# A change to a kernel

A Trainium2 kernel in Tile. Each change is traced through the code before it is run; then its result is given, and at the end why.

## The inputs

From the reference program:

~~~python
D_MODEL = 1024
BATCH = 1
SEQ = 256
DEPTH = 2
CHUNK = 64
Q_BLOCK = 128
N_MEM = 256
EPS = 1e-6
F32 = jnp.float32
GLA_HEADS = 4
GLA_DK = 32
GLA_DV = 64
GLA_GATE_RANK = 16
GLA_GATE_TAU = 16.0
GLA_QK = GLA_HEADS * GLA_DK
GLA_V = GLA_HEADS * GLA_DV
S5_GROUPS = 16
S5_GROUP_CH = 16
S5_STATE = 64
S5_WIDTH = S5_GROUPS * S5_GROUP_CH
S5_DT_MIN = 1e-3
S5_DT_MAX = 1e-1
FOX_HEADS = 8
FOX_DH = 64
FOX_W = FOX_HEADS * FOX_DH
XA_HEADS = 4
XA_DH = D_MODEL // XA_HEADS
D_FF = 2816
N_BRANCH = 3
IN_SIZES = (GLA_QK, GLA_QK, GLA_V, GLA_V, GLA_GATE_RANK, S5_WIDTH, FOX_W, FOX_W, FOX_W, FOX_HEADS, N_BRANCH * D_MODEL)
D_IN = GLA_QK + GLA_QK + GLA_V + GLA_V + GLA_GATE_RANK + S5_WIDTH + 3 * FOX_W + FOX_HEADS + N_BRANCH * D_MODEL
kernel_name = 'hybrid_gla_s5_fox_macaron_sandwich'
~~~

The reference program's inputs, by name, type and shape:

~~~text
x: float32 [1, 256, 1024]
mem: float32 [1, 256, 1024]
ffn1_pre_g: float32 [2, 1024]
ffn1_w_gu: float32 [2, 1024, 5632]
ffn1_w_down: float32 [2, 2816, 1024]
ffn1_post_g: float32 [2, 1024]
mix_pre_g: float32 [2, 1024]
w_in: float32 [2, 1024, 5656]
gla_gate_w: float32 [2, 16, 128]
gla_gate_b: float32 [2, 128]
gla_norm_g: float32 [2, 256]
w_gla_up: float32 [2, 256, 1024]
s5_a_re: float32 [2, 16, 64]
s5_a_im: float32 [2, 16, 64]
s5_log_dt: float32 [2, 16]
s5_b_re: float32 [2, 16, 64, 16]
s5_b_im: float32 [2, 16, 64, 16]
s5_c_re: float32 [2, 16, 16, 64]
s5_c_im: float32 [2, 16, 16, 64]
s5_d: float32 [2, 256]
s5_glu_w: float32 [2, 256, 256]
s5_glu_b: float32 [2, 256]
w_s5_up: float32 [2, 256, 1024]
fox_f_b: float32 [2, 8]
w_fox_up: float32 [2, 512, 1024]
w_mix_out: float32 [2, 1024, 1024]
mix_post_g: float32 [2, 1024]
xa_pre_g: float32 [2, 1024]
xa_mem_g: float32 [2, 1024]
xa_w_q: float32 [2, 1024, 1024]
xa_w_kv: float32 [2, 1024, 2048]
xa_w_o: float32 [2, 1024, 1024]
xa_post_g: float32 [2, 1024]
ffn2_pre_g: float32 [2, 1024]
ffn2_w_gu: float32 [2, 1024, 5632]
ffn2_w_down: float32 [2, 2816, 1024]
ffn2_post_g: float32 [2, 1024]
~~~

## The kernel

This version passes the check below. Parts that the changes do not touch are left out, as marked.

~~~python
import math
from contextlib import ExitStack
import concourse.bass as bass
import concourse.tile as tile
from concourse import mybir
from concourse._compat import with_exitstack
F32 = mybir.dt.float32
F32R = mybir.dt.float32r
BF16 = mybir.dt.bfloat16
I32 = mybir.dt.int32
AF = mybir.ActivationFunctionType
ALU = mybir.AluOpType
AX = mybir.AxisListType
PSUM = bass.MemoryType.PSUM
L, D, SEQ, NMEM, DFF = 2, 1024, 256, 256, 2816
# ... lines 16 to 20 left out
TWO_PI_B = float.fromhex("0x1.fb4p-10")
TWO_PI_C = 2.0 * math.pi - TWO_PI_A - TWO_PI_B
ROUND = 12582912.0
E_F32 = 2.7182817459106445
E_REL = math.log(math.e / E_F32)
PI_IN = 3.1415925
WB = 7
WF = 5
HALF = 1024
WARM = 12
TAIL = 5
C_ID, C_FM, C_P2, C_END = 0, 128, 512, 520
PASSES = ((0, 0), (0, 1), (1, 0))
def full(t):
    return t if isinstance(t, bass.AP) else t[:]
def halves(ap):
    return [ap[:, n * 512:(n + 1) * 512] for n in range(2)]
def two(ap):
    return full(ap).rearrange("p (a b) -> p a b", a=2)
class Trunk:
    def __init__(self, ctx, tc, a):
        self.tc, self.nc, self.a = tc, tc.nc, a
        nc = self.nc
        self.per = ctx.enter_context(tc.tile_pool(name="per", bufs=1))
        self.wp = ctx.enter_context(tc.tile_pool(name="wp", bufs=WB, reuse_waits="tile"))
        self.mm = ctx.enter_context(tc.tile_pool(name="mm", bufs=4, space=PSUM))
        self.pa = ctx.enter_context(tc.tile_pool(name="pa", bufs=1, space=PSUM))
        self.dr = ctx.enter_context(tc.tile_pool(name="dr", bufs=2, space=bass.MemoryType.DRAM))
        self.tasks, self.credit, self.eager = [], 0.0, False
        per = self.per
        self.x = per.tile([128, 2, D], F32, name="x")
        self.cst = per.tile([128, C_END], F32, name="cst")
        self.mhalf = per.tile([128, 8], F32, name="mhalf")
        self.ebase = per.tile([128, 8], F32, name="ebase")
        self.er = per.tile([128, 8, 64], F32, name="er")
        self.ei = per.tile([128, 8, 64], F32, name="ei")
        self.rho = per.tile([128, 8, 64], F32, name="rho")
        self.col = per.tile([128, 40], F32, name="col")
        self.ident = self.cst[:, C_ID:C_ID + 128]
        self.fmask = self.cst[:, C_FM:C_FM + 384]
        self.pow2 = self.cst[:, C_P2:C_P2 + 8]
    def make_plan(self, depth):
        a = self.a
        self.plan = []
        def add(ap, n=2048):
            for c in range(0, n, HALF):
                self.plan.append(ap[:, c:min(c + HALF, n)])
# ... lines 68 to 117 left out
    def fetch(self, upto):
        while self.n_dma < min(upto, len(self.plan)):
            src = self.plan[self.n_dma]
            wf = self.wp.tile([128, HALF], F32, tag="wf", name="wf", bufs=WF)
# ... lines 122 to 125 left out
    def split_next(self, eng=None):
# ... lines 127 to 131 left out
        wf, n = self.raw.pop(i)
# ... lines 133 to 140 left out
    def ahead(self, lag=1):
        while self.n_split < min(len(self.plan), self.n_free + WB - lag):
            self.split_next()
    def take(self):
        while self.n_split <= self.n_take:
            self.split_next()
        self.n_take += 1
        return self.ready.pop(self.n_take - 1)
    def free(self, n=1):
        self.n_free += n
    def start(self, gen, first=False):
        t = [gen, 0]
        self.tasks.insert(0 if first else len(self.tasks), t)
        return t
    def run_tasks(self, share=1.0):
        self.credit += share
        if self.credit < 1.0:
            return
        self.credit -= 1.0
        for t in list(self.tasks):
            t[1] -= 1
            if t[1] <= 0:
                try:
                    t[1] = next(t[0]) or 1
                except StopIteration:
                    self.tasks.remove(t)
    def finish(self, t):
        if t in self.tasks:
            for _ in t[0]:
                pass
            self.tasks.remove(t)
    def tick(self):
        if not self.eager:
            self.ahead()
        self.rest()
    def rest(self, share=1.0):
        self.run_tasks(share)
        if self.eager:
            self.ahead()
    def split(self, h, lo, src, eng=None, vector=False):
# ... lines 181 to 183 left out
        else:
            self.nc.scalar.copy(h, src)
# ... lines 186 to 194 left out
    def gain(self, src):
        g = self.per.tile([128, D], F32, tag="gain", name="gain", bufs=2)
        self.nc.sync.dma_start(g, src.partition_broadcast(128))
        return g
    def gains(self, *names):
        yield 4
        self.gp, *gn = [self.gain(src) for src in names]
        self.gn = gn[0] if gn else None
    def bank(self):
        return self.mm.tile([128, 512], F32, tag="mm", name="mm")
    def pbank(self, i):
        return self.pa.tile([128, 512], F32, tag=f"pa{i}", name="pa")
    def xt(self):
        h = self.per.tile([128, KT, 256], F32R, tag="xth", name="xth")
        lo = self.per.tile([128, KT, 256], F32R, tag="xtl", name="xtl")
        return h, lo
    def proj_cols(self, xt):
        xh, xl = xt
        ps = self.bank()
        for n in range(2):
            h, lo = self.take()
            for k in range(4):
                kk = 4 * n + k
                for i in range(2):
                    w = slice(k * 256 + i * 128, k * 256 + i * 128 + 128)
# ... lines 220 to 224 left out
        if not self.eager:
            self.ahead()
        return ps
    def proj_rows(self, xt):
        xh, xl = xt
        ps = [self.bank(), self.bank()]
        for n in range(4):
            h, lo = self.take()
            for k in range(2):
                kk = 2 * n + k
                c = slice(k * 512, (k + 1) * 512)
                for t in range(2):
                    tk = slice(t * 128, (t + 1) * 128)
# ... lines 238 to 243 left out
    def head(self, width):
        w = [self.take() for _ in range(4)]
        ps = [self.bank(), self.bank()]
        kc = HALF // width
        def go(t, xt, *hooks):
            tk = slice(t * 128, (t + 1) * 128)
            c = 0
            for g in range(2):
                order = ((0, 0), (0, 1), (1, 0), (0, 2), (1, 2), (1, 1)) if g == 0 else (
                    (0, 0), (1, 0), (0, 1), (1, 1), (0, 2), (1, 2))
                for m, (i, n) in enumerate(order):
                    a, b = PASSES[n]
                    for k in range(kc):
                        kk = ((2 * g + i) * kc + k) % KT
                        out = ps[t] if width == 512 else ps[g][:, t * 256:(t + 1) * 256]
                        first = m == 0 and k == 0 and (g == 0 or width == 256)
                        last = m == 5 and k == kc - 1 and (g == 1 or width == 256)
                        for at, hook in hooks:
                            if c == at:
                                hook()
                        c += width // 256
                        self.nc.tensor.matmul(out, lhsT=xt[b][:, kk, tk], rhs=w[2 * g + i][a][:, k * width:(k + 1) * width],
                                              start=first, stop=last)
        return ps, go
    def acc_banks(self):
        return [[self.pbank(2 * t + n) for n in range(2)] for t in range(2)]
# ... lines 270 to 292 left out
    def work(self):
        return self.per.tile([128, D], F32, tag="nw", name="nw", bufs=2)
# ... lines 295 to 322 left out
        V = self.nc.vector
# ... lines 324 to 326 left out
        V.tensor_tensor(o[0], i[0], gg[0], op=ALU.mult)
        ss.append(self.sumsq(i[1], 1))
        r = self.rstd(ss, EPS)
        V.tensor_tensor(o[1], i[1], gg[1], op=ALU.mult)
# ... lines 331 to 340 left out
    def pre3(self, t, q, ps, xt, vector=False):
# ... lines 342 to 346 left out
    def boundary(self, banks, tail, half, width=None, fill=None):
# ... lines 348 to 357 left out
        xt = self.xt()
        st = {}
# ... lines 360 to 408 left out
    def first(self, g, width):
        V = self.nc.vector
        xt = self.xt()
# ... lines 412 to 433 left out
    def ffn(self, xt, ps, pool, extra=None):
        nc = self.nc
        hs = [None] * NFT
        def split_h(j, src):
            hh = pool.tile([128, 256], F32R, tag="hh", name="hh", bufs=6)
            hl = pool.tile([128, 256], F32R, tag="hl", name="hl", bufs=6)
            self.split(hh, hl, src)
            hs[j] = (hh, hl)
        def act(gate, up, n):
            sil = pool.tile([128, n], F32, tag=f"sil{n}", name="sil", bufs=2)
            nc.scalar.activation(sil, gate, AF.Silu)
            h = pool.tile([128, n], F32, tag=f"h{n}", name="h", bufs=2)
            nc.vector.tensor_tensor(h, sil, up, op=ALU.mult)
            return h
        def first_tiles():
            for j, p in enumerate(ps):
                h = [act(p[:, t * 256:t * 256 + 128], p[:, t * 256 + 128:t * 256 + 256], 128) for t in range(2)]
                yield 2
                pt = self.bank()
                for t in range(2):
                    nc.tensor.transpose(pt[:, t * 128:(t + 1) * 128], h[t], self.ident)
                split_h(j, pt[:, 0:256])
        self.start(first_tiles())
        acc = None
        q = 0
        for j in range(2, NFT):
            p = self.proj_cols(xt)
            split_h(j, act(p[:, 0:256], p[:, 256:512], 256))
            self.run_tasks()
            if extra is not None and j == 3:
                self.start(extra())
            if j >= 4 and j % 2 == 0:
                if acc is None:
                    acc = self.acc_banks()
                n = min(2 * q + 2, NFT - TAIL)
                self.rows_step(acc, hs[2 * q:n], 2 * q, NFT)
                q += 1
        return acc, self.tail(acc, hs[n:], n, NFT)
    def s5_setup(self, l, pool):
        nc, a = self.nc, self.a
        V, G, S, T = nc.vector, nc.gpsimd, nc.scalar, nc.tensor
# ... lines 475 to 487 left out
        def exp1(x):
            e, c = t8(), t8()
            G.tensor_tensor(e, self.ebase, x, op=ALU.pow)
# ... lines 491 to 503 left out
        tt(ang, th[:].unsqueeze(1).to_broadcast([128, 8, 8]),
           self.pow2.unsqueeze(2).to_broadcast([128, 8, 8]), ALU.mult)
# ... lines 506 to 515 left out
        S.activation(sh, r, AF.Sin, scale=0.5)
# ... lines 517 to 533 left out
        V.tensor_copy(self.rho, mg4[:].unsqueeze(2).to_broadcast([128, 8, 64]))
# ... lines 535 to 551 left out
        zrb = zr[:].unsqueeze(2).to_broadcast([128, 8, 32])
        zib = zi[:].unsqueeze(2).to_broadcast([128, 8, 32])
# ... lines 554 to 560 left out
        def times(x, k, m):
            return x.unsqueeze(2).to_broadcast([128, 8, m, 32]), k.rearrange("p k j -> p j k").unsqueeze(
                3).to_broadcast([128, 8, m, 32])
# ... lines 564 to 566 left out
        for i in range(2):
            S.copy(wa[:, i, :, 3], bt[:, i])
# ... lines 569 to 572 left out
        m2 = self.m2 = self.per.tile([128, 2, 8, 128], F32, tag="m2", name="m2")
        m3 = self.m3 = self.per.tile([128, 2, 8, 4, 32], F32, tag="m3", name="m3")
        m1 = self.m1 = self.per.tile([128, 8, 4, 32], F32, tag="m1", name="m1")
        for i in range(2):
# ... lines 577 to 579 left out
            for q in range(2):
                ps = self.bank()
                for j in range(4):
                    T.transpose(ps[:, j * 128:(j + 1) * 128], wa[:, i, 4 * q + j].rearrange("p k h -> p (k h)"), self.ident)
                S.copy(m2[:, i, 4 * q:4 * q + 4], ps[:].rearrange("p (a b) -> p a b", a=4))
                yield
        hk = pool.tile([128, 8, 4, 32], F32, tag="hk", name="hk")[0:32]
        G.memset(m1, 0.0)
        for q in range(2):
            ps = self.bank()
            for j in range(4):
                for i in range(2):
                    T.matmul(ps[0:32, j * 128:(j + 1) * 128], lhsT=cz[:, i, 4 * q + j],
# ... lines 593 to 596 left out
        tt(dd, self.ident[0:32, 0:32].unsqueeze(1).to_broadcast([32, 8, 32]),
           col[0:32, 32:40].unsqueeze(2).to_broadcast([32, 8, 32]), ALU.mult)
        tt(hk[:, :, 3], hk[:, :, 3], dd, ALU.add)
        for s in range(4):
            S.copy(m1[32 * s:32 * s + 32, :, 0:4 - s], hk[:, :, s:4])
# ... lines 602 to 605 left out
        for k in range(6):
            m = 1 << k
            cb = cs[:, k + 2, :].unsqueeze(2).to_broadcast([128, 8, m])
            sb = sn[:, k + 2, :].unsqueeze(2).to_broadcast([128, 8, m])
            lo, hi = slice(0, m), slice(m, 2 * m)
# ... lines 611 to 619 left out
    def gla_gates(self, l, psm, com, pool):
        nc, a, col = self.nc, self.a, self.col
        V, S = nc.vector, nc.scalar
        def tl(shape, name):
            return pool.tile(shape, F32, tag=name, name=name)
        z, gd = self.gz, tl([128, 256], "dg")[0:16]
        S.copy(gd, psm[0:16, 0:256])
        S.activation(z[32:40, 256:512], psm[32:40, 0:256], AF.Identity, bias=col[32:40, 5:6])
        yield
        pz = self.pbank(0)
        nc.tensor.matmul(pz[:, 0:256], lhsT=self.gw, rhs=gd, start=True, stop=True)
        S.activation(z[:, 0:256], pz[:, 0:256], AF.Identity, bias=col[:, 4:5])
        zz = self.per.tile([128, D], F32, tag="gain", name="zz", bufs=2)
        ze, zu, zl = zz[:, 0:512], zz[:, 512:1024], tl([128, 512], "zl")
        self.zeu = ze, zu
        S.activation(ze, z, AF.Abs)
        S.activation(ze, ze, AF.Exp, scale=-1.0)
        V.tensor_scalar(z, z, 0.0, None, op0=ALU.min)
        yield
        V.tensor_scalar(zu, ze, 1.0, None, op0=ALU.add)
# ... lines 640 to 642 left out
        V.tensor_tensor(z, z, zl, op=ALU.subtract)
        V.tensor_tensor(z, z, zu, op=ALU.add)
        g = tl([128, 256], "g")
        V.tensor_tensor_scan(g, self.scan0, z[:, 0:256], 0.0, op0=ALU.mult, op1=ALU.add)
        yield
        self.fc = com.tile([128, 256], F32, tag="fc", name="fc")
        V.tensor_tensor_scan(self.fc[32:40], self.scan0[32:40, 1:2].to_broadcast([8, 256]), z[32:40, 256:512], 0.0,
                             op0=ALU.mult, op1=ALU.add)
        eg, ieg, dg = tl([128, 256], "eg"), tl([128, 256], "ieg"), tl([128, 256], "dg")
        S.activation(eg, g, AF.Exp, scale=1.0 / 16.0)
        S.activation(ieg, g, AF.Exp, scale=-1.0 / 16.0)
        g3 = g[:].rearrange("p (c i) -> p c i", c=4)
        V.tensor_tensor(dg[:].rearrange("p (c i) -> p c i", c=4), g3[:, :, 63:64].to_broadcast([128, 4, 64]), g3,
                        op=ALU.subtract)
        S.activation(dg, dg, AF.Exp, scale=1.0 / 16.0)
        self.ge = (eg, ieg, dg)
    def gla(self, l, psm, vg, sgg, ggain, com, pool):
# ... lines 660 to 681 stand in the diff
        kdt = tl([128, 512], "zl")[:, 0:256].rearrange("p (a b) -> p a b", a=2)
        S.copy(kdt, two(pkt[:, 0:256]))
        yield
# ... lines 685 to 696 stand in the diff
        st = tl([128, 3, 64], "st")
        pds = [self.pbank(0), self.pbank(1)]
        for c in range(3):
            r = slice(64 * (c % 2), 64 * (c % 2) + 64)
            for h in range(4):
                T.matmul(pds[c % 2][32 * h:32 * h + 32, (c // 2) * 64:(c // 2) * 64 + 64],
                         lhsT=kdt[r, c // 2, 32 * h:32 * h + 32], rhs=vg[r, c // 2, h * 64:h * 64 + 64],
                         start=True, stop=True)
        V.tensor_copy(st[:, 0], pds[0][:, 0:64])
# ... lines 706 to 735 stand in the diff
            for k in range(2):
                T.transpose(pot[:, k * 256 + t * 128:k * 256 + t * 128 + 128],
                            on[:, t * 256 + k * 128:t * 256 + k * 128 + 128], ident)
        goh = com.tile([128, 2, 256], F32R, tag="goh", name="goh")
# ... lines 740 to 769 stand in the diff
        V.memset(xs[:, :, :, 0:1], 0.0)
        z4 = [z[:, i].rearrange("p (j c) -> p j c", j=8)[:, :, 0:63] for i in range(2)]
# ... lines 772 to 777 stand in the diff
        yield
        tt(x4[1], z4[0], e4[1], ALU.mult)
        tt(w4, z4[1], e4[0], ALU.mult)
        tt(x4[1], x4[1], w4, ALU.add)
        yield 2
        for j in range(8):
            for i in range(2):
                T.matmul(py[:, j * 64:(j + 1) * 64], lhsT=m3[:, i, j].rearrange("p k h -> p (k h)"), rhs=xs[:, i, j],
                         start=False, stop=j == 7 and i == 1)
        yu, y2 = z[:, 0], z[:, 1]
        S.activation(y2, py, AF.Square)
        yield
        V.tensor_scalar(y2, y2, 0.044715, 1.0, op0=ALU.mult, op1=ALU.add)
        tt(y2, y2, py, ALU.mult)
        S.activation(w, y2, AF.Tanh, scale=math.sqrt(2.0 / math.pi))
        yield
        V.scalar_tensor_tensor(yu, w, 1.0, py, op0=ALU.add, op1=ALU.mult)
        yv = com.tile([128, 4, 2, 64], F32, tag="suh", name="yv")
        yd = self.dr.tile([128, 512], F32, tag="yd", name="yd")
        nc.sync.dma_start(yd, yu)
        yd = yd[:].rearrange("(e g) (r n) -> e r g n", e=4, r=4)
        for t in range(4):
# ... lines 800 to 806 stand in the diff
                         rhs=yv[:, k], start=(k == 0), stop=(k == 1))
        for c in range(2):
            S.activation(y2[:, c * 256:(c + 1) * 256], pg[:, c * 256:(c + 1) * 256], AF.Tanh, scale=0.25,
                         bias=self.hb[:, c:c + 1])
        yield
        for k in range(2):
# ... lines 813 to 820 stand in the diff
            S.activation(oh[:, k], src[:, k], AF.Copy, scale=0.25)
            V.scalar_tensor_tensor(ol[:, k], src[:, k], 0.25, oh[:, k].bitcast(F32), op0=ALU.mult, op1=ALU.subtract)
        self.s5_out = (soh, sol, 2)
    def fox_tiles(self, q, pool):
        nc, a = self.nc, self.a
        fq = pool.tile([128, 4, 256], F32, tag="fq", name="fq")
        fk = pool.tile([128, 4, 256], F32, tag="fk", name="fk")
        nc.sync.dma_start(fq[64:128], a["onehot"][0:64, 4 * q:4 * q + 4])
        nc.sync.dma_start(fk[64:128], a["onehot"][64:128, 4 * q:4 * q + 4])
        return fq, fk
    def fox_proj(self, fqk, xt):
        S, V = self.nc.scalar, self.nc.vector
        fcb = self.fc[32:40].unsqueeze(1).to_broadcast([8, 4, 256])
        for dst, sc in zip(fqk, (-0.125, 1.0)):
            ps = two(self.proj_cols(xt))
            for hh in range(2):
                S.activation(dst[0:64, hh:hh + 3:2], ps[64 * hh:64 * hh + 64], AF.Copy, scale=sc)
            if sc == 1.0:
                V.tensor_copy(dst[64:72], fcb)
            else:
                V.tensor_scalar(dst[96:104], fcb, -1.0, None, op0=ALU.mult)
            self.rest()
    def fox(self, q, fqk, fv, out, pool):
        nc = self.nc
        V, S, T = nc.vector, nc.scalar, nc.tensor
        fq, fk = fqk
        spans = ((0, slice(0, 128)), (1, slice(128, 384)))
        lms, pts = {}, {}
        def tl(shape, name):
            return pool.tile(shape, F32, tag=name, name=name, bufs=2)
        def logits(i):
            lg = self.pbank(0)
            T.matmul(lg[:, 0:128], lhsT=fq[:, i, 0:128], rhs=fk[:, i, 0:128], start=True, stop=True)
            T.matmul(lg[:, 128:384], lhsT=fq[:, i, 128:256], rhs=fk[:, i], start=True, stop=True)
            lm, nm, sm = tl([128, 512], "lm")[:, 0:384], tl([128, 2], "nm"), tl([128, 2], "sm")
# ... lines 856 to 863 left out
                V.tensor_scalar(lm[:, c], lm[:, c], sm[:, b:b + 1], None, op0=ALU.mult)
        def turn(i):
            lm, _ = lms.pop(i)
            pt = self.pbank(1)
            for n in range(3):
                T.transpose(pt[:, n * 128:(n + 1) * 128], lm[:, n * 128:(n + 1) * 128], self.ident)
            pts[i] = tl([128, 512], "ptn")[:, 0:384]
            S.copy(pts[i], pt[:, 0:384])
# ... lines 872 to 878 stand in the diff
            T.matmul(o[:, 0:256], lhsT=fv[:, 0, c], rhs=p[:, 0:256], start=True, stop=False)
            T.matmul(o[:, 128:256], lhsT=fv[:, 1, c], rhs=p[:, 256:384], start=False, stop=True)
            if i % 2:
                hp = (4 * q + i) // 2
                self.split_ps(out[0][:, hp], out[1][:, hp], pf[0][:, 0:256])
        for s in range(7):
            if s >= 3:
# ... lines 886 to 888 left out
            if s < 4:
                logits(s)
                self.n_logits = s + 1
# ... lines 892 to 894 left out
    def s5_load(self, l, psu, com):
        nc, a = self.nc, self.a
        su = com.tile([128, 4, 2, 64], F32, tag="suh", name="su")
        for q in range(2):
            nc.scalar.copy(su[:, :, q], psu[:, q * 256:(q + 1) * 256].rearrange("p (c s) -> p s c", s=4))
        self.u4 = com.tile([128, 8, 64], F32, tag="sul", name="u4")
# ... lines 901 to 905 left out
        self.glw = com.tile([128, 2, 256], F32, tag="glw", name="glw")
        nc.sync.dma_start(self.glw, a["s5_glu"][l])
        self.hb = com.tile([128, 2], F32, tag="hb", name="hb")
        nc.vector.tensor_scalar(self.hb, self.col[:, 2:4], 0.5, None, op0=ALU.mult)
    def mixer(self, l, xt, pvr, com):
        tc, nc = self.tc, self.nc
        V, S, G = nc.vector, nc.scalar, nc.gpsimd
        fox = tuple(com.tile([128, 4, 256], F32R, tag=n, name=n) for n in ("foh", "fol"))
        fx = self.fox_tiles(0, com)
        with tc.tile_pool(name=f"gla_{l}", bufs=1, reuse_waits="tile") as gp:
            ggain = gp.tile([128, 256], F32, tag="ggain", name="ggain")
            nc.sync.dma_start(ggain, self.a["gla_norm_g"][l].partition_broadcast(128))
            self.scan0 = gp.tile([128, 256], F32, tag="scan0", name="scan0")
# ... lines 919 to 931 stand in the diff
            for k in range(KT):
                w = slice(k * 64, (k + 1) * 64)
                self.mm3(psm[0:64, 0:256], (wh[:, w], wl[:, w]), (xh[:, k, :], xl[:, k, :]), k == 0, k == KT - 1)
            self.free()
            gla = self.start(self.gla(l, psm, vg, sgg, ggain, com, gp))
            self.run_tasks()
            self.ahead()
            for t in range(2):
                S.copy(vg[:, t], pvr[t][:, 0:256])
                sg = gp.tile([128, 256], F32, tag="g", name="sg")
                S.activation(sg, pvr[t][:, 256:512], AF.Tanh, scale=0.5)
                V.scalar_tensor_tensor(sgg[:, t], sg, 1.0, pvr[t][:, 256:512], op0=ALU.add, op1=ALU.mult)
            self.eager = True
            pqk = self.proj_cols(xt)
            qs = gp.tile([128, 256], F32, tag="qs", name="qs")
            ks = gp.tile([128, 256], F32, tag="ks", name="ks")
            S.activation(qs, pqk[:, 0:256], AF.Copy, scale=32.0 ** -0.5)
            S.copy(ks, pqk[:, 256:512])
            self.qk = qs, ks
# ... lines 951 to 956 stand in the diff
            pv = self.proj_rows(xt)
            for t in range(2):
                S.copy(fv[:, t], pv[t])
            self.rest()
# ... lines 961 to 990 stand in the diff
        gt = pool.tile([128, 512], F32, tag="gt", name="gt", bufs=2)
        self.nc.scalar.activation(gt, ps, AF.Tanh, scale=0.5)
        self.rest()
        return gt
    def up(self, branch, ahead=True):
        oh, ol, nk = branch
        w = self.take()
        pu = self.bank()
        for i in range(2):
            for k in range(nk):
                s = slice((i * nk + k) * 128, (i * nk + k + 1) * 128)
# ... lines 1002 to 1007 left out
    def merge2(self, b, c0, gts, branch, acc):
        V = self.nc.vector
        for c, gt in zip((c0, c0 + 1), gts):
            pu = self.up(branch)
            if b == 0:
                V.scalar_tensor_tensor(acc[:, c], gt, 1.0, pu, op0=ALU.add, op1=ALU.mult)
            else:
                V.scalar_tensor_tensor(gt, gt, 1.0, pu, op0=ALU.add, op1=ALU.mult)
                self.nc.gpsimd.tensor_tensor(acc[:, c], acc[:, c], gt, op=ALU.add)
            self.run_tasks(branch[2] / 4)
    def merge_last(self, gts, branch, acc):
        V, S = self.nc.vector, self.nc.scalar
        mt = self.xt()
        prev = None
        for c in range(5):
            if c < 4:
                gt = gts[c]
# ... lines 1025 to 1028 left out
            if c:
                sl = slice(2 * c - 2, 2 * c)
                V.scalar_tensor_tensor(mt[1][:, sl], two(acc[:, c - 1]), 0.5, mt[0][:, sl].bitcast(F32),
                                       op0=ALU.mult, op1=ALU.subtract)
            if c < 4:
                V.tensor_tensor(acc[:, c], acc[:, c], gt, op=ALU.add)
                self.nc.scalar.activation(mt[0][:, 2 * c:2 * c + 2], two(acc[:, c]), AF.Copy, scale=0.5)
        return mt
    def xa_mem(self, l, com):
        ms = [com.tile([128, D], F32, tag=n, name="mem") for n in ("fq", "fk")]
        for t in range(2):
            self.nc.sync.dma_start(ms[t], self.a["mem"][t * 128:(t + 1) * 128])
        gm = com.tile([128, D], F32, tag="fv", name="gm")
        self.nc.sync.dma_start(gm, self.a["xa_mem_g"][l].partition_broadcast(128))
        yield 6
        self.mem = ms
        for m in ms:
            r = self.rstd([self.sumsq(x, n) for n, x in enumerate(halves(m))], EPS)
            yield
            for x, g in zip(halves(m), halves(gm)):
                self.nc.vector.scalar_tensor_tensor(x, x, r, g, op0=ALU.mult, op1=ALU.mult)
            yield
    def xa_mem_t(self, mt):
        for t in range(2):
            self.turned(t, self.mem[t], mt)
            yield
    def xa_softmax(self, h, qt, kt, pts, com, pool):
        V, S, T = self.nc.vector, self.nc.scalar, self.nc.tensor
        yield
        lg = self.pbank(h % 2)
        for t in range(2):
            for k in range(2):
                tk = slice(t * 128, (t + 1) * 128)
                self.mm3(lg[:, t * 256:(t + 1) * 256], [q[:, k, tk] for q in qt],
                         [kk[h // 2][:, 2 * (h % 2) + k] for kk in kt], k == 0, k == 1)
        nm = pool.tile([128, 2], F32, tag="nm", name="nm", bufs=2)
        sm = pool.tile([128, 2], F32, tag="sm", name="sm", bufs=2)
        V.tensor_reduce(nm, two(lg), axis=AX.X, op=ALU.max, negate=True)
        p = com.tile([128, 512], F32, tag="gt", name="p", bufs=2)
        for t in range(2):
            c = slice(t * 256, (t + 1) * 256)
# ... lines 1070 to 1072 left out
        for t in range(2):
            c = slice(t * 256, (t + 1) * 256)
            V.tensor_scalar(p[:, c], p[:, c], sm[:, t:t + 1], None, op0=ALU.mult)
        yield
        pp = self.pbank(2 + h % 2)
        for m in range(2):
            for t in range(2):
                T.transpose(pp[:, m * 256 + t * 128:m * 256 + t * 128 + 128],
                            p[:, t * 256 + m * 128:t * 256 + m * 128 + 128], self.ident)
        tags = (("lm", 2), ("ptn", 2)) if h < 2 else ((("suh", 1), ("sul", 1)), (("m1", 1), ("glw", 1)))[h - 2]
        pts[h] = [(self.per if n == "m1" else com).tile([128, 2, 256], F32R, tag=n, name="pt", bufs=b) for n, b in tags]
        self.split_ps(*pts[h], pp)
    def xa_value(self, h, v, pt, ot):
        po = self.bank()
        for i in range(2):
            e = slice(h * 256 + i * 128, h * 256 + i * 128 + 128)
            for m in range(2):
                self.mm3(po[:, i * 256:(i + 1) * 256], [x[m][h // 2][:, e.start % 512:e.start % 512 + 128] for x in v],
                         [x[:, m] for x in pt], m == 0, m == 1)
        self.split_ps(ot[0][:, 2 * h:2 * h + 2], ot[1][:, 2 * h:2 * h + 2], po)
    def xa(self, xt, mt, kt, com, lp, pool):
        S, V = self.nc.scalar, self.nc.vector
        for q in (2, 3):
            self.xa_key(q, mt, kt)
            self.run_tasks()
        pts, tasks = {}, []
        for h in range(4):
            qt = [com.tile([128, 2, 256], F32R, tag=n, name="qT") for n in ("goh", "gol")]
# ... lines 1101 to 1103 left out
            tasks.append(self.start(self.xa_softmax(h, qt, kt, pts, com, pool)))
            self.run_tasks()
        vh = lp.tile([128, 2, D], F32R, tag="acc", name="v")
        vl = com.tile([128, 2, 512], F32R, tag="fv", name="v")
        vl = [[vl[:, t], lp.tile([128, 512], F32R, tag="gt", name="v", bufs=2)] for t in range(2)]
        v = [halves(vh[:, t]) for t in range(2)], vl
        ot = self.xt()
        for n in range(2):
# ... lines 1112 to 1114 left out
            self.run_tasks()
            if n == 0:
                self.finish(tasks[0])
                self.finish(tasks[1])
                vals = self.start(self.xa_values((0, 1), v, pts, ot))
        for t in tasks:
            self.finish(t)
        self.finish(vals)
# ... lines 1123 to 1132 left out
    def xa_key(self, q, mt, kt):
        c = slice(2 * (q % 2), 2 * (q % 2) + 2)
        self.split_ps(*[k[q // 2][:, c] for k in kt], self.proj_cols(mt))
    def run(self, depth=L):
# ... lines 1137 to 1141 left out
        warm = self.bank()
# ... lines 1143 to 1146 left out
        gn = self.gain(a["ffn1_pre_g"][0])
        nc.sync.dma_start(self.ident, a["cst"][:, C_ID:C_ID + 128])
# ... lines 1149 to 1153 left out
        nc.sync.dma_start(self.cst[:, C_ID + 128:], a["cst"][:, C_ID + 128:])
        xt, ps = self.first(gn, 256)
        for l in range(depth):
            self.start(self.gains(a["ffn1_post_g"][l], a["mix_pre_g"][l]))
            self.gw = self.per.tile([16, 128], F32, tag="gw", name="gw")
            nc.sync.dma_start(self.gw, a["gla_gate_w"][l])
            with tc.tile_pool(name=f"f1_{l}", bufs=1, reuse_waits="tile") as pool:
                acc, tail = self.ffn(xt, ps, pool, lambda: self.s5_setup(l, pool))
                xt, ps = self.boundary(acc, tail, True, width=512)
            with tc.tile_pool(name=f"mx_{l}", bufs=1, reuse_waits="tile") as com:
                late, lp, acc, gts = self.mixer(l, xt, ps, com)
                with tc.tile_pool(name=f"xa_{l}", bufs=1, reuse_waits="tile") as pool:
                    mt = tuple(self.per.tile([128, KT, 256], F32R, tag=n, name="mt") for n in ("m2", "m3"))
                    xt = self.merge_last(gts, self.s5_out, acc)
                    mem = self.start(self.xa_mem_t(mt))
# ... lines 1169 to 1173 left out
                    self.finish(mem)
                    tail = self.tail(banks, pairs[KT - TAIL:], KT - TAIL, KT)
                    kt = [[com.tile([128, 4, 256], F32R, tag=n, name="kT") for n in ns] for ns in (("foh", "fol"), ("fq", "fk"))]
                    xt, _ = self.boundary(banks, tail, False, fill=lambda q: self.xa_key(q, mt, kt))
                    self.pool_every = 0
                    self.start(self.gains(a["xa_post_g"][l], a["ffn2_pre_g"][l]))
                    banks, tail = self.xa(xt, mt, kt, com, lp, pool)
# ... lines 1181 to 1183 left out
            self.start(self.gains(a["ffn2_post_g"][l], *([] if end else [a["ffn1_pre_g"][l + 1]])))
            with tc.tile_pool(name=f"f2_{l}", bufs=1, reuse_waits="tile") as pool:
                acc, tail = self.ffn(xt, ps, pool)
                if end:
                    self.store(acc, tail)
                else:
                    xt, ps = self.boundary(acc, tail, True, width=256)
# ... lines 1191 to 1195 left out
def _layout(inp):
    import numpy as np
    f = {k: np.asarray(v) for k, v in inp.items()}
# ... lines 1199 to 1203 left out
    def chunks(w):
        n = w.shape[2] // 256
        return np.ascontiguousarray(w.reshape(L, KT, 128, n, 256).transpose(0, 3, 2, 1, 4)).reshape(L, n, 128, 2048)
    def rows(w):
        return np.ascontiguousarray(
            w.reshape(L, -1, 2, 128, w.shape[2]).transpose(0, 1, 3, 2, 4)).reshape(L, -1, 128, 2 * w.shape[2])
    def rows4(w):
        return np.ascontiguousarray(
            w.reshape(L, -1, 4, 128, w.shape[2]).transpose(0, 1, 3, 2, 4)).reshape(L, -1, 128, 4 * w.shape[2])
    o["x"] = np.ascontiguousarray(f["x"].reshape(2, 128, D).transpose(1, 0, 2))
    o["mem"] = np.ascontiguousarray(f["mem"].reshape(NMEM, D))
    for i in (1, 2):
        gu = f[f"ffn{i}_w_gu"].reshape(L, KT, 128, 2, NFT, 128).transpose(0, 4, 2, 1, 3, 5)
        o[f"ffn{i}_gu"] = np.ascontiguousarray(gu).reshape(L, NFT, 128, 2048)
        o[f"ffn{i}_dn"] = f[f"ffn{i}_w_down"].reshape(L, NFT, 128, D)
    w = f["w_in"]
    sizes = [("gq", 128), ("gk", 128), ("gv", 256), ("gr", 256), ("gd", 16), ("su", 256), ("fq", 512), ("fk", 512),
             ("fv", 512), ("ff", 8), ("gates", 3072)]
    p, at = {}, 0
    for name, n in sizes:
        p[name] = w[:, :, at:at + n]
        at += n
    o["w_cols"] = chunks(np.concatenate([p[n] for n in ("gq", "gk", "su", "fq", "fk", "gates")], axis=2))
    small = np.zeros((L, D, 64), np.float32)
    small[:, :, 0:16] = p["gd"]
    small[:, :, 32:40] = p["ff"]
    o["w_small"] = np.ascontiguousarray(small.reshape(L, KT, 128, 64).transpose(0, 2, 1, 3)).reshape(L, 128, 512)
    o["w_gvr"] = rows4(np.concatenate([p["gv"], p["gr"]], axis=2))
    o["w_fv"] = rows4(p["fv"])
    gu_, su_, fu_ = f["w_gla_up"], f["w_s5_up"], f["w_fox_up"]
    o["w_up"] = np.stack([np.ascontiguousarray(
        cols(x).reshape(L, 4, 2, 128, 2, 128).transpose(0, 1, 3, 2, 4, 5)).reshape(L, 4, 128, 512)
        for x in (gu_, su_)], axis=1)
    o["w_fup"] = np.ascontiguousarray(
# ... lines 1238 to 1241 left out
    o["xa_v"] = np.concatenate([rows4(f["xa_w_kv"][:, :, D + n * 512:D + (n + 1) * 512]) for n in range(2)], axis=1)
    o["xa_o"] = rows(f["xa_w_o"])
    for n in ("ffn1_pre_g", "ffn1_post_g", "mix_pre_g", "mix_post_g", "xa_pre_g", "xa_mem_g", "xa_post_g",
              "ffn2_pre_g", "ffn2_post_g", "gla_norm_g", "gla_gate_w"):
        o[n] = np.ascontiguousarray(f[n])
    pair = [4 * (j % 2) + j // 2 for j in range(8)]
    col = np.zeros((L, 128, 40), np.float32)
# ... lines 1249 to 1254 left out
    col[:, :, 24:32] = np.repeat(f["s5_log_dt"].reshape(L, 8, 2)[:, pair], 64, axis=2).transpose(0, 2, 1)
    o["cols"] = col
    bt = np.zeros((L, 2, 64, 2, 8, 2, 16), np.float32)
    ct = np.zeros((L, 2, 64, 2, 8, 2, 16), np.float32)
    for i, (b, c) in enumerate((("s5_b_re", "s5_c_re"), ("s5_b_im", "s5_c_im"))):
        bb = f[b].reshape(L, 8, 2, 64, 16)[:, pair]
        cc = f[c].reshape(L, 8, 2, 16, 64)[:, pair]
        for g in range(2):
            bt[:, g, :, i, :, g, :] = bb[:, :, g].transpose(0, 2, 1, 3)
            ct[:, g, :, i, :, g, :] = cc[:, :, g].transpose(0, 3, 1, 2)
    o["s5_bt"] = bt.reshape(L, 128, 2, 8, 32)
    o["s5_ct"] = ct.reshape(L, 128, 2, 8, 32)
    o["s5_glu"] = np.ascontiguousarray(f["s5_glu_w"].reshape(L, 2, 128, 256).transpose(0, 2, 1, 3))
    cst = np.zeros((128, C_END), np.float32)
    r = np.arange(128)
    cst[:, C_ID:C_ID + 128] = np.eye(128)
    for c in (0, 256):
        cst[:, C_FM + c:C_FM + c + 128] = np.where(r[:, None] >= r[None, :], 0.0, -NEG)
    o["scan0"] = (np.arange(256) % 64 != 0).astype(np.float32)
    cst[:, C_P2:C_P2 + 8] = (2.0 ** np.arange(8))[None, :]
    o["cst"] = cst
    o["gmask"] = np.ascontiguousarray(
        np.tile((np.arange(64)[None, :] >= (r % 64)[:, None]).astype(np.int32), (1, 4)))
    oh = np.zeros((128, 8, 256), np.float32)
    for h in range(8):
        oh[h, h, :] = 1.0
        oh[96 + h, h, :] = 1.0
    o["onehot"] = oh
    return o
def kernel(**inputs):
    import numpy as _np
# ... lines 1286 to 1299 left out
~~~

## The check

Each version is built for the chip and then run in the instruction-level simulator with its race detector on. The run must end, and the outputs must be finite and agree with the reference within bounds. A version can fail by a data race, a semaphore race, a deadlock, NaN or inf, wrong values, a read of memory that it has not written, or a refusal by the build. The simulator fills memory that was never written with NaN and refuses most reads of bytes that still belong to an earlier tile. Tile gives a tile its slot at its first write; tiles of one tag take their slots in the order in which the code first writes them, while other ready work may be reordered; a deadlock over slots is found when the kernel is built.

## Change 1, to the kernel above

~~~diff
--- before.py
+++ after.py
@@ -660,22 +660,19 @@
         yield from self.gla_gates(l, psm, com, pool)
         yield
         qs, ks = self.qk
-        nc, ident, qb = self.nc, self.ident, self.qb
+        nc, ident = self.nc, self.ident
         V, S, G, T = nc.vector, nc.scalar, nc.gpsimd, nc.tensor
         eg, ieg, kd = self.ge
         def tl(shape, name):
             return pool.tile(shape, F32, tag=name, name=name)
-        kie, keg = tl([128, 256], "g"), self.zeu[0][:, 0:256]
+        qk = self.per.tile([128, 4, 256], F32, tag="nw", name="qk", bufs=2)
+        kie, keg, qf, qr = (qk[:, i] for i in range(4))
+        V.tensor_tensor(kd, ks, kd, op=ALU.mult)
         V.tensor_tensor(kie, ks, ieg, op=ALU.mult)
+        V.tensor_tensor(qf, qs, eg, op=ALU.mult)
+        yield
         V.tensor_tensor(keg, ks, eg, op=ALU.mult)
-        for i, e in ((0, eg), (1, ieg)):
-            if i:
-                G.tensor_tensor(kd, ks, kd, op=ALU.mult)
-            for h in range(4):
-                p = slice(32 * h, 32 * h + 32)
-                G.tensor_tensor(qb[i][p, :, h, :], qs[p].rearrange("p (c i) -> p c i", c=4),
-                                e[p].rearrange("p (c i) -> p c i", c=4), op=ALU.mult)
-        yield 2
+        V.tensor_tensor(qr, qs, ieg, op=ALU.mult)
         pkt = self.pbank(1)
         for t in range(2):
             T.transpose(pkt[:, t * 128:(t + 1) * 128], kd[:, t * 128:(t + 1) * 128], ident)
@@ -685,12 +682,14 @@
         asel = two(self.zeu[1])
         for pr in range(2):
             at = self.pbank(pr)
-            for c in (2 * pr, 2 * pr + 1):
-                o = slice(64 * (c % 2), 64 * (c % 2) + 64)
-                cc = slice(c * 64, c * 64 + 64)
-                for i, k in ((0, kie), (1, keg)):
-                    T.matmul(at[o, i * 256:(i + 1) * 256], lhsT=k[:, cc], rhs=qb[i][:, c].rearrange("p h i -> p (h i)"),
-                             start=True, stop=True)
+            for i, k, q in ((0, kie, qf), (1, keg, qr)):
+                for c in (2 * pr, 2 * pr + 1):
+                    o = slice(64 * (c % 2), 64 * (c % 2) + 64)
+                    cc = slice(c * 64, c * 64 + 64)
+                    for h in range(4):
+                        p = slice(32 * h, 32 * h + 32)
+                        T.matmul(at[o, i * 256 + h * 64:i * 256 + h * 64 + 64], lhsT=k[p, cc], rhs=q[p, cc],
+                                 start=True, stop=True)
             S.copy(asel[:, pr], at[:, 256:512])
             V.copy_predicated(asel[:, pr], self.gmask, at[:, 0:256])
             yield
@@ -706,30 +705,37 @@
         for c in (1, 2):
             V.scalar_tensor_tensor(st[:, c], st[:, c - 1], eg[:, c * 64 + 63:c * 64 + 64],
                                    pds[c % 2][:, (c // 2) * 64:(c // 2) * 64 + 64], op0=ALU.mult, op1=ALU.add)
-        yield
         po = self.pbank(3)
-        for c in range(4):
+        def out(c, h):
+            r = 64 * (c % 2)
+            return po[r:r + 64, (c // 2) * 256 + h * 64:(c // 2) * 256 + h * 64 + 64]
+        first = {0: True, 1: True}
+        def intra(c):
             r = slice(64 * (c % 2), 64 * (c % 2) + 64)
             for h in range(4):
-                o = po[r, (c // 2) * 256 + h * 64:(c // 2) * 256 + h * 64 + 64]
-                if c:
-                    T.matmul(o, lhsT=qb[0][:, c, h, :], rhs=st[:, c - 1, :], start=True, stop=False)
-                T.matmul(o, lhsT=asel[r, c // 2, h * 64:h * 64 + 64], rhs=vg[r, c // 2, h * 64:h * 64 + 64],
-                         start=(c == 0), stop=True)
-            if c == 1:
-                yield
+                T.matmul(out(c, h), lhsT=asel[r, c // 2, h * 64:h * 64 + 64], rhs=vg[r, c // 2, h * 64:h * 64 + 64],
+                         start=first.pop(c, False), stop=c == 0)
+        intra(0)
+        intra(1)
+        yield
+        intra(2)
+        intra(3)
+        for c in (1, 2, 3):
+            for h in range(4):
+                p = slice(32 * h, 32 * h + 32)
+                T.matmul(out(c, h), lhsT=qf[p, c * 64:c * 64 + 64], rhs=st[p, c - 1, :], start=False, stop=True)
         osq, on = tl([128, 512], "zl"), self.zeu[0]
         o8 = osq[:].rearrange("p (a b) -> p a b", a=8)
         S.activation(osq, po, AF.Square)
         ov, orr = tl([128, 8], "ov"), tl([128, 8], "orr")
-        G.tensor_tensor(sgg, sgg, ggain[:].unsqueeze(1).to_broadcast([128, 2, 256]), op=ALU.mult)
+        V.tensor_tensor(sgg, sgg, ggain[:].unsqueeze(1).to_broadcast([128, 2, 256]), op=ALU.mult)
         V.tensor_reduce(ov, o8, axis=AX.X, op=ALU.add)
         V.tensor_scalar(ov, ov, 1.0 / 64.0, EPS, op0=ALU.mult, op1=ALU.add)
         G.tensor_tensor(orr, ov, self.mhalf, op=ALU.pow)
         yield
         V.tensor_tensor(o8, po[:].rearrange("p (a b) -> p a b", a=8), orr[:].unsqueeze(2).to_broadcast([128, 8, 64]),
                         op=ALU.mult)
-        V.scalar_tensor_tensor(on, osq, 0.5, sgg[:].rearrange("p a b -> p (a b)"), op0=ALU.mult, op1=ALU.mult)
+        V.scalar_tensor_tensor(on, osq, 0.5, sgg.rearrange("p a b -> p (a b)"), op0=ALU.mult, op1=ALU.mult)
         yield 2
         pot = self.pbank(3)
         for t in range(2):
@@ -740,30 +746,32 @@
         gol = com.tile([128, 2, 256], F32R, tag="gol", name="gol")
         self.split_ps(goh, gol, pot)
         self.gla_out = (goh, gol, 2)
-    def s5(self, l, com, pool):
+    def s5(self, l, com):
         nc, u4 = self.nc, self.u4
         V, S, T = nc.vector, nc.scalar, nc.tensor
         m1, m2, m3 = self.m1, self.m2, self.m3
         er, ei, rho = (x[:].rearrange("p j c -> p (j c)") for x in (self.er, self.ei, self.rho))
         def tt(o, x, y, op):
             V.tensor_tensor(o, x, y, op=op)
+        yield 3
         vr, vi = self.bank(), self.bank()
         for i, v in enumerate((vr, vi)):
             for j in range(8):
                 T.matmul(v[:, j * 64:(j + 1) * 64], lhsT=m2[:, i, j], rhs=u4[:, j], start=j == 0, stop=j == 7)
-        z = pool.tile([128, 2, 512], F32, tag="z5", name="z5")
-        w = pool.tile([128, 512], F32, tag="w5", name="w5")
+        z = self.per.tile([128, 2, 512], F32, tag="gain", name="z5", bufs=2)
+        w = com.tile([128, 512], F32, tag="w5", name="w5")
         tt(z[:, 0], vr, er, ALU.mult)
         tt(w, vi, ei, ALU.mult)
         tt(z[:, 0], z[:, 0], w, ALU.add)
+        yield
         tt(z[:, 1], vi, er, ALU.mult)
         tt(w, vr, ei, ALU.mult)
         tt(z[:, 1], z[:, 1], w, ALU.subtract)
-        yield
-        py = self.pbank(3)
+        py = self.pbank(2)
         for j in range(8):
             T.matmul(py[:, j * 64:(j + 1) * 64], lhsT=m1[:, j].rearrange("p k h -> p (k h)"), rhs=u4[:, j],
                      start=j == 0, stop=False)
+        yield
         for i in range(2):
             V.tensor_tensor_scan(z[:, i], rho, z[:, i], 0.0, op0=ALU.mult, op1=ALU.add)
         xs = self.per.tile([128, 2, 8, 64], F32, tag="m2", name="xs")
@@ -772,6 +780,7 @@
         e4 = [e[:, :, 0:63] for e in (self.er, self.ei)]
         x4 = [xs[:, i, :, 1:64] for i in range(2)]
         w4 = w[:].rearrange("p (j c) -> p j c", j=8)[:, :, 0:63]
+        yield
         tt(x4[0], z4[0], e4[0], ALU.mult)
         tt(w4, z4[1], e4[1], ALU.mult)
         tt(x4[0], x4[0], w4, ALU.subtract)
@@ -800,7 +809,7 @@
             nc.sync.dma_start(yv[:, t].rearrange("p q c -> p (q c)"), yd[3 - t])
         yv = yv[:].rearrange("p t q c -> p q t c")
         yield 3
-        pg = self.pbank(3)
+        pg = self.pbank(2)
         for c in range(2):
             for k in range(2):
                 T.matmul(pg[:, c * 256:(c + 1) * 256], lhsT=self.glw[:, k, c * 128:(c + 1) * 128],
@@ -813,8 +822,8 @@
             V.scalar_tensor_tensor(w[:, k * 256:(k + 1) * 256].rearrange("p (t c) -> p t c", t=4),
                                    y2[:, k * 256:(k + 1) * 256].rearrange("p (t c) -> p t c", t=4), 1.0, yv[:, k],
                                    op0=ALU.add, op1=ALU.mult)
-        soh = com.tile([128, 2, 256], F32R, tag="goh", name="soh")
-        sol = com.tile([128, 2, 256], F32R, tag="gol", name="sol")
+        soh = com.tile([128, 2, 256], F32R, tag="sul", name="soh")
+        sol = com.tile([128, 2, 256], F32R, tag="suh", name="sol")
         src = w[:].rearrange("p (q t c) -> p q t c", q=2, t=4)
         oh, ol = (x[:].rearrange("p q (c t) -> p q t c", t=4) for x in (soh, sol))
         for k in range(2):
@@ -872,7 +881,7 @@
         pf = [None]
         def value(i):
             if i % 2 == 0:
-                pf[0] = self.pbank(2) if i else self.bank()
+                pf[0] = self.bank()
             o = pf[0][64 * (i % 2):64 * (i % 2) + 64]
             c = slice((4 * q + i) * 64, (4 * q + i) * 64 + 64)
             p = pts.pop(i)
@@ -919,13 +928,10 @@
             nc.sync.dma_start(self.scan0, self.a["scan0"].partition_broadcast(128))
             self.gmask = gp.tile([128, 256], I32, tag="gmask", name="gmask")
             nc.sync.dma_start(self.gmask, self.a["gmask"])
-            self.qb = [self.per.tile([128, 4, 4, 64], F32, tag="nw", name="qb", bufs=2) for _ in range(2)]
-            for qb in self.qb:
-                G.memset(qb, 0.0)
             self.gz = gp.tile([128, 512], F32, tag="z", name="z")
-            G.memset(self.gz[:, 256:512], 0.0)
-            vg = gp.tile([128, 2, 256], F32, tag="vg", name="vg")
-            sgg = gp.tile([128, 2, 256], F32, tag="sgg", name="sgg")
+            V.memset(self.gz[:, 256:512], 0.0)
+            vs = self.per.tile([128, 2, 2, 256], F32, tag="nw", name="vs", bufs=2)
+            vg, sgg = vs[:, 0], vs[:, 1]
             xh, xl = xt
             wh, wl = self.take()
             psm = self.bank()
@@ -951,6 +957,7 @@
             self.rest()
             psu = self.proj_cols(xt)
             self.s5_load(l, psu, com)
+            s5 = self.start(self.s5(l, com))
             self.rest()
             self.fox_proj(fx, xt)
             fv = com.tile([128, 2, 512], F32, tag="fv", name="fv")
@@ -961,30 +968,28 @@
             f0 = self.start(self.fox(0, fx, fv, fox, com), True)
             gts = [self.gates(xt, com) for _ in range(2)]
             self.finish(gla)
-        self.start(self.gains(self.a["mix_post_g"][l], self.a["xa_pre_g"][l]))
         late = tc.tile_pool(name=f"late_{l}", bufs=1, reuse_waits="tile")
         lp = late.__enter__()
         acc = lp.tile([128, 4, 512], F32, tag="acc", name="acc")
-        with tc.tile_pool(name=f"s5_{l}", bufs=1, reuse_waits="tile") as sp:
-            s5 = self.start(self.s5(l, com, sp))
-            while self.n_logits < 4:
-                self.run_tasks()
-            fx = self.fox_tiles(1, com)
-            self.fox_proj(fx, xt)
-            self.finish(f0)
-            f1 = self.start(self.fox(1, fx, fv, fox, com), True)
-            self.merge2(0, 0, gts, self.gla_out, acc)
-            self.merge2(0, 2, [self.gates(xt, com) for _ in range(2)], self.gla_out, acc)
-            for c in (0, 2):
-                gts = [self.gates(xt, com) for _ in range(2)]
-                if c == 0:
-                    self.finish(f1)
-                    mem = self.xa_mem(l, com)
-                    self.start(mem)
-                self.merge2(2, c, gts, fox + (4,), acc)
-            gts = [self.gates(xt, com) for _ in range(2)] + [self.gates(xt, lp) for _ in range(2)]
-            self.finish(s5)
-            self.eager = False
+        while self.n_logits < 4:
+            self.run_tasks()
+        fx = self.fox_tiles(1, com)
+        self.fox_proj(fx, xt)
+        self.finish(f0)
+        f1 = self.start(self.fox(1, fx, fv, fox, com), True)
+        self.merge2(0, 0, gts, self.gla_out, acc)
+        self.merge2(0, 2, [self.gates(xt, com) for _ in range(2)], self.gla_out, acc)
+        for c in (0, 2):
+            gts = [self.gates(xt, com) for _ in range(2)]
+            if c == 0:
+                self.finish(f1)
+                mem = self.xa_mem(l, com)
+                self.start(mem)
+            self.merge2(2, c, gts, fox + (4,), acc)
+        gts = [self.gates(xt, com) for _ in range(2)] + [self.gates(xt, lp) for _ in range(2)]
+        self.finish(s5)
+        self.gp, self.gn = self.gain(self.a["mix_post_g"][l]), self.gain(self.a["xa_pre_g"][l])
+        self.eager = False
         return late, lp, acc, gts
     def gates(self, xt, pool):
         ps = self.proj_cols(xt)
~~~

### Trace

1. The hunks in order.
- `gla` head: `qb` is dropped. A new `qk` [128,4,256] on tag `nw` (bufs=2) holds `kie, keg, qf, qr`. The products move to VectorE.
- Score matmuls: now per head, with `k[p, cc]` and `q[p, cc]` on 32 partitions, into `at = pbank(pr)`.
- `po` (pbank 3): new `intra`, new start flags, then per-head `qf`/`st` matmuls. The `sgg` multiply moves to VectorE.
- `s5`: `z` moves to tag `gain`, `w` to `com`, `py` and `pg` to pbank 2, `soh/sol` to tags `sul/suh`. Yields are added.
- `fox.value`: `pf[0]` is always `self.bank()`.
- `mixer`: `vs` on tag `nw` holds `vg, sgg`. The memset of `gz` moves to VectorE. `s5` starts after `s5_load`. The `s5_` pool is removed, and the gains load at the end of `mixer`.

2. Operands of the score matmuls. For pr=0, i=0, c=0, `o` is 0:64 and `cc` is 0:64. h=0 has `p`=0:32 and writes columns 0:64. h=1 has `p`=32:64 and writes 64:128. h=2 writes 128:192 and h=3 (`p`=96:128) writes 192:256. The last trip, pr=1, i=1, c=3, h=3, writes `at[64:128, 448:512]`. Each has K=32, M=64, N=64. Both operands start on the same partition, 0/32/64/96, and the output starts at 0 or 64. All indices are in bounds, and no operand lies in PSUM.

3. Do the score values match the old ones? The old `qb[i]` was block-diagonal, so the K=128 product for head h summed only rows 32h..32h+32. The new matmul sums exactly those rows. `qf = qs*eg` pairs with `kie`, and `qr = qs*ieg` pairs with `keg`, as `qb[0]` and `qb[1]` did. Every matmul has `start=True, stop=True`, so it overwrites, and cleared bits leave the other columns' data intact. The arithmetic is unchanged.

4. Do these matmuls collide in the bank? The Trainium skill, "TensorE: Matmul & The Clock Gate", states that the row tile follows the start partition of the operands, and that matmuls in different row groups run concurrently. So h=0..3 are four row tiles. For fixed i and c, all four write `at[o, ...]`: one bank, partitions 0:64, quadrants 0 and 1, with only the columns differing. The Trainium skill, "PSUM — Partial Sum Buffer", states that different row tiles may not access one bank at the same time, that software must synchronise them, and that such writes into one bank × quadrant raise the collision error. Disjoint columns give no relief there.

5. What orders h=0 against h=1? The loop body is only `T.matmul(at[o, i * 256 + h * 64:...], lhsT=k[p, cc], rhs=q[p, cc], start=True, stop=True)`. No other engine's access lies between the two, and there is no data dependence, since the columns are disjoint. Tile gives two TensorE instructions on one tile queue order only, which does not keep row tiles apart. All four share the single tile `at`. The old loop used all 128 rows per matmul, so no row tiles existed there. The old `pds` loop sends rows 0:64 and rows 64:128 to `pds[c % 2]`, different banks, which avoids the same conflict. The new loop has an unordered bank conflict from its second matmul on, on every schedule.

6. Start flags on `po`. `first = {0: True, 1: True}` gives `start=True` to (c=0, h=0) and (c=1, h=0) only. The first clears pbank 3 on quadrants 0–1, the second on quadrants 2–3. The later heads and `intra(2)`, `intra(3)` (columns 256:512) find clear bits and overwrite. The `qf`/`st` matmuls for c=1,2,3 find set bits and add. `gla` and `s5` no longer share pbank 3, and no printed line writes it in between. The flags give the right sums.

7. Row tiles on `po`. `intra(0)` reads rows 0:64 and writes partitions 0:64. `intra(1)` reads rows 64:128 and writes partitions 64:128 of the same bank, so the quadrants differ. The final loop repeats the fault of step 5: for c=1, h=0..3 use rows 32h and all write `po[64:128, h*64:...]`. The step from `intra(3)` (rows 64:128, partitions 64:128) to c=1, h=0 (rows 0:32, partitions 64:128) also changes row tile within the same quadrants. This is a second conflict, later in program order.

8. Tag `nw`, two slots. `vs` and `qk` are each 1024 fp32, 4096 bytes per partition, the size of `work()`. They replace the two `qb` tiles, so the count of live tiles stays two. `vg` is written by `S.copy(vg[:, t], ...)` and `sgg` by the `scalar_tensor_tensor` in `mixer`, both before `gla` reads them. All four parts of `qk` are written before the score loop. `sgg` is now a contiguous view, so `sgg.rearrange("p a b -> p (a b)")` merges cleanly.

9. Tag `gain`, two slots. `zz` takes one and `z5` the other during the mixer. `zz` lives until the `pot` transposes read `on`. `z5` needs the slots of the earlier `gp` and `gn` to be free, and their last reads are in `boundary`, whose lines are left out. The new gains come after `self.finish(s5)` and need both tiles released, and `gla` and `s5` have both been fully emitted by then. No cycle shows in the printed lines.

10. Tags `suh` and `sul`, one slot each. `suh` runs `su`, `yv`, `sol`. `sol` is first written after the `w` products, which are the last readers of `yv`, and it reads `w` and `oh` only. `sul` runs `u4`, `soh`, and the last read of `u4` is in the `py` matmuls, well before. The later `pt` tiles follow `merge_last`. Both chains close.

11. pbank 2 now holds `py` then `pg`, and `fox` has left it. `py` has `start=j == 0` and writes the whole 128 partitions, so the later j overwrite and the `m3` matmuls add. `pg` is written after the last read of `py`, the `yu` product. On tag `mm` (4 slots), `pf[0]` is held across two `value` calls, while `vr, vi` are held across one yield and `proj_rows` takes two. A slot deadlock here is possible in principle, but the `fox` loop and `proj_rows` lines that fix the interleaving are left out. `m1..m3`, `er`, `ei` come from `s5_setup`, whose end point is also not printed.

12. Space. `vg`, `sgg` (2 KiB each) leave `gp`, and the `g` slot stays. `w5` adds 2 KiB to `com` for its whole life, and the 6 KiB `s5_` pool goes. The total cannot be formed, and the growth is small.

13. Weighing. The conflict of steps 4–5 is certain on every schedule and is met at the second score matmul of layer 0. The conflict of step 7 follows it. A slot deadlock (step 11) would come earlier, at build, but no printed line establishes it. The forecast is a PSUM bank conflict between row tiles in `at`.

Verdict before the run: it fails with a data race (chance of passing: 14 in 100).

### Result

The version failed with a data race.

~~~text
PsumBankConflict: PSUM bank conflict (core 0): PE WRITE(pa_2840) and the earlier PE WRITE(pa_2840) both use PSUM bank 4, partitions 0-31, and nothing orders them: the earlier instruction is PE instruction #1656 and engine PE is only synchronized with PE instructions through #1581. PSUM collision: two Tensor Engine matmuls from different row tiles (stationary operands at SBUF partitions 0 and 32, tiling mode 32x64) write the same PSUM bank quadrant (partitions 0-63 and 0-63) without ordering. The PE array runs different row tiles of one tiling mode concurrently; on trn2 this is NRT error 1004 (PSUM_COLLISION) at 4 or more fp32 columns per matmul and silently wrong sums at 1-2 columns.
Prior Instruction I-2841 :  PE Matmult wait:S[DVE_49]>=281 out=[dt.float32@pa_2840_set:[[512, 64], [1, 64]]] in=[dt.float32@qk_2765_set+512:[[1024, 32], [1, 64]], dt.float32@qk_2765_set:[[1024, 32], [1, 64]]] start_tensor_calc=True stop_tensor_calc=True tile_size=(32, 64) tile_position=(0, 0) 
Current Instruction I-2842 :  PE Matmult out=[dt.float32@pa_2840_set+64:[[512, 64], [1, 64]]] in=[dt.float32@qk_2765_set+33280:[[1024, 32], [1, 64]], dt.float32@qk_2765_set+32768:[[1024, 32], [1, 64]]] start_tensor_calc=True stop_tensor_calc=True tile_size=(32, 64) tile_position=(32, 0) 
~~~

## Trying a fix

Steps 4 and 5 found it: I-2841 is head 0 (`tile_position=(0, 0)`), I-2842 head 1 (`tile_position=(32, 0)`, output +64), both in `pa_2840`, bank 4. Step 7's `qf`/`st` loop repeats it on `po`. Here each row tile can get its own tile, or all 128 rows can be used.

~~~diff
--- before.py
+++ after.py
@@ -681,17 +681,19 @@
         yield
         asel = two(self.zeu[1])
-        for pr in range(2):
-            at = self.pbank(pr)
+        for h in range(4):
+            at = self.pbank(h % 2)
+            p = slice(32 * h, 32 * h + 32)
+            hs = slice(64 * h, 64 * h + 64)
             for i, k, q in ((0, kie, qf), (1, keg, qr)):
-                for c in (2 * pr, 2 * pr + 1):
+                for c in range(4):
                     o = slice(64 * (c % 2), 64 * (c % 2) + 64)
                     cc = slice(c * 64, c * 64 + 64)
-                    for h in range(4):
-                        p = slice(32 * h, 32 * h + 32)
-                        T.matmul(at[o, i * 256 + h * 64:i * 256 + h * 64 + 64], lhsT=k[p, cc], rhs=q[p, cc],
-                                 start=True, stop=True)
-            S.copy(asel[:, pr], at[:, 256:512])
-            V.copy_predicated(asel[:, pr], self.gmask, at[:, 0:256])
-            yield
+                    n = i * 128 + (c // 2) * 64
+                    T.matmul(at[o, n:n + 64], lhsT=k[p, cc], rhs=q[p, cc], start=True, stop=True)
+            for pr in range(2):
+                S.copy(asel[:, pr, hs], at[:, 128 + pr * 64:192 + pr * 64])
+                V.copy_predicated(asel[:, pr, hs], self.gmask[:, 0:64], at[:, pr * 64:pr * 64 + 64])
+            if h % 2:
+                yield
         st = tl([128, 3, 64], "st")
         pds = [self.pbank(0), self.pbank(1)]
@@ -721,8 +723,12 @@
         intra(2)
         intra(3)
-        for c in (1, 2, 3):
+        for c, b in ((1, kie), (2, keg), (3, qr)):
+            V.memset(b, 0.0)
             for h in range(4):
                 p = slice(32 * h, 32 * h + 32)
-                T.matmul(out(c, h), lhsT=qf[p, c * 64:c * 64 + 64], rhs=st[p, c - 1, :], start=False, stop=True)
+                V.tensor_copy(b[p, h * 64:h * 64 + 64], st[p, c - 1])
+            r = 64 * (c % 2)
+            T.matmul(po[r:r + 64, (c // 2) * 256:(c // 2) * 256 + 256], lhsT=qf[:, c * 64:c * 64 + 64], rhs=b,
+                     start=False, stop=True)
         osq, on = tl([128, 512], "zl"), self.zeu[0]
         o8 = osq[:].rearrange("p (a b) -> p a b", a=8)
~~~

Each `at` now serves one row tile, and heads 2 and 3 reuse pbank 0 and 1 only after the ScalarE and VectorE reads. On `po` the state product takes all 128 rows against a block-diagonal state in the dead `kie`, `keg`, `qr`, so no space is added. The count of yields is unchanged. Remaining risks are a stale read that the first error hid, and the bank use between `intra` tiles. Chance of passing: 70 in 100.

The patched version stopped with an error in the simulator.

~~~text
RuntimeError: I-3001: start=False matmul into pa_2999 outside an open accumulation group in that PSUM bank (none started, already stopped, or the data belongs to another group): missing start=True?
~~~

### A second try, on top of the first

The row-tile conflict no longer stops the run; one that it hid now shows, in the flags that step 6 passed. The message names I-3001, a `start=False` matmul into `pa_2999`. That is likely `po`: its next ids are 3000 and 3001, the first two matmuls of `intra(0)`. Head 0 has `start=first.pop(c, False)`, so True, and `stop=c == 0`, also True, so it opens and closes a group. Head 1 then has `start=False` with no group open. The change's `first` and `stop` lines set this off. The repair here keeps a group open from its start to its last matmul. Each chunk gets its own: chunk 0 starts and stops per head as before the change; chunks 1 to 3 start with the 256-column state product and stop at head 3.

~~~diff
--- before.py
+++ after.py
@@ -709,26 +709,20 @@
                                    pds[c % 2][:, (c // 2) * 64:(c // 2) * 64 + 64], op0=ALU.mult, op1=ALU.add)
         po = self.pbank(3)
-        def out(c, h):
-            r = 64 * (c % 2)
-            return po[r:r + 64, (c // 2) * 256 + h * 64:(c // 2) * 256 + h * 64 + 64]
-        first = {0: True, 1: True}
-        def intra(c):
-            r = slice(64 * (c % 2), 64 * (c % 2) + 64)
-            for h in range(4):
-                T.matmul(out(c, h), lhsT=asel[r, c // 2, h * 64:h * 64 + 64], rhs=vg[r, c // 2, h * 64:h * 64 + 64],
-                         start=first.pop(c, False), stop=c == 0)
-        intra(0)
-        intra(1)
-        yield
-        intra(2)
-        intra(3)
-        for c, b in ((1, kie), (2, keg), (3, qr)):
+        bd = (kie, keg, qr)
+        for c, b in enumerate(bd):
             V.memset(b, 0.0)
             for h in range(4):
                 p = slice(32 * h, 32 * h + 32)
-                V.tensor_copy(b[p, h * 64:h * 64 + 64], st[p, c - 1])
-            r = 64 * (c % 2)
-            T.matmul(po[r:r + 64, (c // 2) * 256:(c // 2) * 256 + 256], lhsT=qf[:, c * 64:c * 64 + 64], rhs=b,
-                     start=False, stop=True)
+                V.tensor_copy(b[p, h * 64:h * 64 + 64], st[p, c])
+        for c in range(4):
+            r = slice(64 * (c % 2), 64 * (c % 2) + 64)
+            n = (c // 2) * 256
+            if c:
+                T.matmul(po[r, n:n + 256], lhsT=qf[:, c * 64:c * 64 + 64], rhs=bd[c - 1], start=True, stop=False)
+            for h in range(4):
+                T.matmul(po[r, n + h * 64:n + h * 64 + 64], lhsT=asel[r, c // 2, h * 64:h * 64 + 64],
+                         rhs=vg[r, c // 2, h * 64:h * 64 + 64], start=c == 0, stop=c == 0 or h == 3)
+            if c == 1:
+                yield
         osq, on = tl([128, 512], "zl"), self.zeu[0]
         o8 = osq[:].rearrange("p (a b) -> p a b", a=8)
~~~

Every `start=False` matmul on `po` now follows an open group of its own chunk, and one group closes before the next opens. A later start clears bits only, so finished sums stay. `fox` already passes with a wide start and a narrower stop. The order of row tiles is again that of the passing kernel. What remains is a fault further on, such as a stale read. Chance of passing: 75 in 100.

The patched version passed the check.

The pass confirms the row-tile cure together with the group cure; the run before it got past the score matmuls but stopped before the state products, so no run tested the row tiles on `po` apart from the groups, and nothing was run on a chip. The patch cures the fault and gives up running `intra(1)` to `intra(3)` ahead of the state products. It also gives up the per-head state products: each chunk's product spans 128 rows again, against a block-diagonal state that VectorE fills. In the score loop, heads 2 and 3 now wait for pbank 0 and 1 to be read. "The order of row tiles is again that of the passing kernel" is wrong: that kernel alternated per head, while here one wide product precedes four.

## Why change 1 failed

The rule is in the Trainium skill, "PSUM — Partial Sum Buffer": different row tiles of one tiling mode may not write one bank × quadrant unordered, even at disjoint columns. At 64 columns a chip raises error 1004, so it is harmed too (not run on a chip). The earlier kernel was protected by its zero-filled `qb`, which let each score matmul and each state product span 128 rows.

The runs showed a second rule, as the message puts it: for matmuls like these here, the simulator takes a `start=False` matmul only inside a group still open in that bank, and here the `stop=True` of head 0 closed it. By the same page a stop flag has no observable effect on the hardware: the bits stay set or clear as the starts and writes left them. Heads 1 to 3 of chunk 0 would therefore overwrite there as step 6 says, so this one is a refusal by the check, not a wrong sum.

The trace in hindsight. Steps 4 and 5 decided it and named the reported pair, h=0 against h=1. Step 4's "partitions 0:64, quadrants 0 and 1" holds for even c; for odd c, `o` is 64:128, quadrants 2 and 3, with the same conflict. Step 7's per-head conflict on `po` follows the same rule, but no run reached it. Its remark that `intra(3)` to c=1, h=0 "changes row tile" compares a 64×64 tile with a 32×64 tile, while the message limits the conflict to one tiling mode, so that pair is unsettled.

Step 6 weighed the bits and not the groups: `stop=c == 0` closes the group at head 0, which the simulator refused at the next matmul. Steps 9 and 11 rested on left-out lines, and step 12 formed no total. The failing version built and ran, and the patched version passed with the same tags and pools, which settles the slot deadlock and the space doubt. The values of step 3 are borne out for the patched version, which keeps those operand pairs.

To carry over. When a 128-row matmul is split into matmuls on different partition slices of `lhsT` and `rhs`, check whether any two of one tiling mode from different row tiles write the same PSUM bank and quadrant with no wait or explicit drain that orders them; disjoint columns and TensorE queue order do not separate such row tiles. For the simulator, check too, for matmuls like these, that each `start=False` matmul comes after the `start=True` that opens its group and not after the matmul whose `stop=True` closes it.
